# A change to a kernel

A Trainium2 kernel in Tile for eight cores. Each change is traced through the code before it is run; then its result is given, and at the end why.

## The inputs

From the reference program:

~~~python
D_MODEL = 1024
BATCH = 1
SEQ = 1024
DEPTH = 2
MIX_WIDTH = D_MODEL
POOL_WIDTH = D_MODEL // 4
SG_WIDTH = D_MODEL // 4
SB_WIDTH = D_MODEL // 2
POOL_WINDOWS = (2, 4, 8, 16)
N_POOL_GROUPS = len(POOL_WINDOWS)
POOL_GW = POOL_WIDTH // N_POOL_GROUPS
CHUNK = 128
SG_HEADS = 4
SG_HD = SG_WIDTH // SG_HEADS
SB_HD = 64
SB_HEADS = SB_WIDTH // SB_HD
Q_BLOCK = 128
IN_COLS = POOL_WIDTH + 2 * SG_WIDTH + 3 * SB_WIDTH
D_FF = 4 * D_MODEL
EPS = 1e-6
kernel_name = "hybrid_pool_sgmlp_stickbreak_block"
_drawn_inputs = setup_float32
def setup_float32(seed: int = 0) -> dict:
    key = jax.random.key(0)
    ks = jax.random.split(key, 16)
    f32 = jnp.float32
    nrm = lambda k, shape, s: jax.random.normal(k, shape, f32) * s
    return {
        "x": jax.random.normal(ks[0], (BATCH, SEQ, D_MODEL), f32),
        "norm1": 1.0 + nrm(ks[1], (DEPTH, D_MODEL), 0.02),
        "w_in": nrm(ks[2], (DEPTH, D_MODEL, IN_COLS), D_MODEL ** -0.5),
        "pool_w": nrm(ks[3], (DEPTH, N_POOL_GROUPS, POOL_GW, POOL_GW), POOL_GW ** -0.5),
        "pool_scale": 1.0 + nrm(ks[4], (DEPTH, POOL_WIDTH), 0.02),
        "sg_norm": 1.0 + nrm(ks[5], (DEPTH, SG_WIDTH), 0.02),
        "sg_w": nrm(ks[6], (DEPTH, SG_HEADS, CHUNK, CHUNK), 0.5 * CHUNK ** -0.5),
        "sg_b": 1.0 + nrm(ks[7], (DEPTH, SG_HEADS, CHUNK), 0.1),
        "w_out": nrm(ks[8], (DEPTH, MIX_WIDTH, D_MODEL), MIX_WIDTH ** -0.5),
        "norm2": 1.0 + nrm(ks[9], (DEPTH, D_MODEL), 0.02),
        "w_up": nrm(ks[10], (DEPTH, D_MODEL, D_FF), D_MODEL ** -0.5),
        "w_down": nrm(ks[11], (DEPTH, D_FF, D_MODEL), 0.5 * D_FF ** -0.5),
        "final_norm": 1.0 + nrm(ks[12], (D_MODEL,), 0.02),
    }
def setup_float32(seed=0):
    import zlib
    import numpy as np
    out = dict(_drawn_inputs(seed))
    spreads = {}
    factors = {'norm1': 3.154, 'pool_scale': 6.15, 'sg_norm': 8.0, 'norm2': 4.087, 'final_norm': 2.892}
    for name, (base, spread) in spreads.items():
        noise = np.random.default_rng([zlib.crc32(name.encode()), seed]).standard_normal(out[name].shape)
        drawn = base * np.exp(spread * noise) if base else spread * noise
        out[name] = __import__('jax').numpy.asarray(drawn.astype(out[name].dtype))
    for name, factor in factors.items():
        out[name] = (out[name] * factor).astype(out[name].dtype)
    return out
def setup_inputs():
    return {k: jnp.asarray(v).astype(jnp.bfloat16) for k, v in setup_float32(0).items()}
~~~

## The kernel

This version passes the check below. Lines that stand in the diff are not repeated here, as marked.

~~~python
import numpy as np
import ml_dtypes
import concourse.bass as bass
from concourse import mybir
from concourse.masks import make_identity
from contextlib import ExitStack
A = mybir.ActivationFunctionType
O = mybir.AluOpType
BF = mybir.dt.bfloat16
F32 = mybir.dt.float32
I32 = mybir.dt.int32
G = [list(range(8))]
D = 1024
EPS = 1e-6
POOL_W = (2, 4, 8, 16)
RSQRT_MAGIC = 0x5F3759DF
def input_shard_spec():
    c = ("core_a", "core_b", "hbm")
    return {
        "w_up": (None, None, c),
        "w_down": (None, c, None),
        "sg_w": (None, None, "hbm", None),
        "sg_b": (None, None, "hbm"),
    }
def _tables():
    tab = np.zeros((8, 128, 516), np.float32)
    s = np.concatenate([np.arange(64), np.arange(-32, 0)])[:, None]
    t = np.arange(64)[None, :]
    for c in range(8):
        for h in range(2):
            for i, w in enumerate(POOL_W):
                cnt = np.minimum(t + 64 * c + 512 * h + 1, w)
                tab[c, 0:96, 256 * h + 64 * i:256 * h + 64 * i + 64] = ((t - s >= 0) & (t - s < w)) / cnt - (t == s)
        tab[c, :, 512] = c % 2
        tab[c, :, 513] = 1 - c % 2
        tab[c, :, 514] = (np.arange(128) // 64) == c % 2
    return tab.astype(ml_dtypes.bfloat16).reshape(8 * 128, 516)
def kernel(tc, ins, outs):
    nc = tc.nc
    out = outs[0]
    tab_d = nc.inline_tensor(_tables(), name="tab")
    pid = nc.sync.partition_id()
    vpid = nc.vector.partition_id()
    with ExitStack() as st:
        cst = st.enter_context(tc.sbuf_pool(name="cst", bufs=1))
        wp = st.enter_context(tc.sbuf_pool(name="wp", bufs=1))
# ... lines 47 to 57 stand in the diff
        r0 = 0
        for nm, n in (("norm1", 16), ("norm2", 16), ("pool_scale", 4)):
# ... lines 60 to 92 stand in the diff
        nc.gpsimd.memset(dmask[:], 0.0)
        nc.gpsimd.affine_select(out=dmask[:], in_=dmask[:], compare_op=O.is_ge, fill=-30000.0,
                                base=-1, pattern=[[-1, 128]], channel_multiplier=1)
        zeros = cst.tile([128, 1], BF, name="zeros")
# ... lines 97 to 102 stand in the diff
        p = ps("t", BF)
        for k in range(8):
            nc.tensor.transpose(p[:, 128 * k:128 * k + 128], x0[:, 128 * k:128 * k + 128], ident[:])
        for h in range(2):
            nc.vector.tensor_copy(xT[h][:], p[:].rearrange("p (k t) -> p k t", k=8)[:, :, 64 * h:64 * h + 64])
        p = ps("s", BF)
        nc.tensor.transpose(p[:, 0:44], vecs[:], ident[0:44, 0:44])
        vT = cst.tile([128, 44], F32, name="vT")
        nc.vector.tensor_copy(vT[:], p[:, 0:44])
        g1 = [vT[:, 8 * l:8 * l + 8] for l in range(2)]
        g2 = [vT[:, 16 + 8 * l:24 + 8 * l] for l in range(2)]
        psc = [vT[:, 32 + 2 * l:34 + 2 * l] for l in range(2)]
        gf = vT[:, 36:44]
        par = cst.tile([128, 4], F32, name="par")
        nc.vector.tensor_copy(par[:], tab[:, 512:516])
        gsg, pw, sgb, sgT = [], [], [], []
        def small_params(l):
            t = cst.tile([64, 256], BF, name=f"gsg{l}")
            nc.scalar.dma_start(out=t[:], in_=ins["sg_norm"][l:l + 1, :].broadcast_to([64, 256]))
            gsg.append(t)
            t = cst.tile([128, 2, 128], BF, name=f"pw{l}")
            nc.vector.memset(t[:], 0.0)
            for e in range(2):
                nc.scalar.dma_start(out=t[64 * e:64 * e + 64, :, 64 * e:64 * e + 64],
                                    in_=ins["pool_w"][l].rearrange("(j e) c d -> e c j d", e=2)[e])
            pw.append(t)
            t = cst.tile([128, 2, 64], BF, name=f"sgb{l}")
            for e in range(2):
                nc.scalar.dma_start(out=t[64 * e:64 * e + 64, :, :],
                                    in_=ins["sg_b"][l].rearrange("(j e) t -> e j t", e=2)[e].unsqueeze(0).broadcast_to([64, 2, 64]))
            sgb.append(t)
            raw = cst.tile([64, 4, 128], BF, name=f"sgw{l}", tag="sgw")
            nc.scalar.dma_start(out=raw[:], in_=ins["sg_w"][l].rearrange("h t s -> t h s"))
            cat = cst.tile([64, 4, 128], BF, name=f"sgc{l}", tag="sgc")
            tmp = cst.tile([64, 4, 64], BF, name=f"sgx{l}", tag="sgx")
            nc.vector.tensor_scalar(out=tmp[:], in0=raw[:, :, 0:64], scalar1=par[0:64, 1:2], scalar2=None, op0=O.mult)
            nc.vector.scalar_tensor_tensor(out=cat[:, :, 0:64], in0=raw[:, :, 64:128], scalar=par[0:64, 0:1], in1=tmp[:],
                                           op0=O.mult, op1=O.add)
            nc.vector.tensor_scalar(out=cat[:, :, 64:128], in0=raw[:, :, 0:64], scalar1=par[0:64, 0:1], scalar2=None, op0=O.mult)
            nc.gpsimd.affine_select(out=cat[:, :, 0:64], in_=cat[:, :, 0:64], compare_op=O.is_ge, fill=0.0, base=0,
                                    pattern=[[0, 4], [-1, 64]], channel_multiplier=1)
            p = ps("s", BF)
            for h in range(4):
                nc.tensor.transpose(p[:, 64 * h:64 * h + 64], cat[:, h, :], ident[0:64, 0:64])
            t = cst.tile([128, 4, 64], BF, name=f"sgT{l}")
# ... lines 148 to 295 stand in the diff
                a = st_[i]
# ... lines 297 to 420 stand in the diff
~~~

## The check

Each version is built for the chip and then run in the instruction-level simulator with its race detector on. The run must end, and the outputs must be finite and agree with the reference within bounds. A version can fail by a data race, a semaphore race, a deadlock, NaN or inf, wrong values, a read of memory that it has not written, or a refusal by the build. The simulator fills memory that was never written with NaN and refuses most reads of bytes that still belong to an earlier tile. Tile gives a tile its slot at its first write; tiles of one tag take their slots in the order in which the code first writes them, while other ready work may be reordered; a deadlock over slots is found when the kernel is built.

## Change 1, to the kernel above

~~~diff
--- before.py
+++ after.py
@@ -47,11 +47,11 @@
         sb = st.enter_context(tc.sbuf_pool(name="sb", bufs=2))
         at = st.enter_context(tc.sbuf_pool(name="at", bufs=3))
         pp = st.enter_context(tc.psum_pool(name="pp", bufs=1))
-        banks = {"f": 3, "z": 2, "t": 1, "s": 2}
+        banks = {"f": 2, "z": 2, "t": 1, "s": 3}
         def ps(tag, dtype=F32):
             n = 512 if dtype == F32 else 1024
             return pp.tile([128, n], dtype, tag=tag, name="ps_" + tag, bufs=banks[tag])
-        x0 = cst.tile([128, D], BF, name="x0")
+        x0 = sb.tile([128, D], BF, name="x0", tag="fo", bufs=1)
         for h in range(2):
             nc.sync.dma_start(out=x0[64 * h:64 * h + 64, :], in_=ins["x"][0][bass.ds(pid * 64 + 512 * h, 64), :])
         vecs = cst.tile([44, 128], BF, name="vecs")
@@ -60,33 +60,34 @@
             nc.scalar.dma_start(out=vecs[r0:r0 + n, :], in_=ins[nm][:, :].flatten().rearrange("(k p) -> k p", p=128))
             r0 += n
         nc.scalar.dma_start(out=vecs[36:44, :], in_=ins["final_norm"][:].rearrange("(k p) -> k p", p=128))
-        def load_w1(l):
-            w = {}
-            src = ins["w_in"][l].rearrange("(k p) c -> p k c", p=128)
-            for nm, parts in (("q", ((768, 512),)), ("k", ((1280, 512),)), ("v", ((1792, 512),)),
-                              ("va", ((512, 256), (0, 256))), ("u", ((256, 256),))):
-                t = wp.tile([128, 8, sum(n for _, n in parts)], BF, name="w" + nm)
-                o = 0
-                for c0, n in parts:
-                    for k0 in range(0, 8, 4):
-                        nc.sync.dma_start(out=t[:, k0:k0 + 4, o:o + n], in_=src[:, k0:k0 + 4, c0:c0 + n])
-                    o += n
-                w[nm] = t
-            return w
-        def load_w2(l):
-            w = {}
-            for nm, src, kk in (("o", "w_out", 8), ("up", "w_up", 8), ("dn", "w_down", 4)):
-                s = ins[src][l].rearrange("(k p) c -> p k c", p=128)
-                t = wp.tile([128, kk, s.shape[2]], BF, name="w" + nm)
-                step = kk // 4 if nm == "o" else kk // 2
+        SYNC = mybir.DependencyInfo(mybir.DependencyClass.Sync, mybir.DependencyReason.DATA)
+        W = [{}, {}]
+        PARTS = {"q": ("w_in", ((768, 512),), 2), "k": ("w_in", ((1280, 512),), 2), "v": ("w_in", ((1792, 512),), 2),
+                 "va": ("w_in", ((512, 256), (0, 256)), 4), "u": ("w_in", ((256, 256),), 4),
+                 "o": ("w_out", ((0, 1024),), 1), "up": ("w_up", ((0, 512),), 2), "dn": ("w_down", ((0, 1024),), 1)}
+        def load(l, nm, dep=None):
+            src, parts, step = PARTS[nm]
+            s = ins[src][l].rearrange("(k p) c -> p k c", p=128)
+            kk = s.shape[1]
+            t = wp.tile([128, kk, sum(n for _, n in parts)], BF, name="w" + nm)
+            o = 0
+            for c0, n in parts:
                 for k0 in range(0, kk, step):
-                    nc.sync.dma_start(out=t[:, k0:k0 + step, :], in_=s[:, k0:k0 + step, :])
-                w[nm] = t
-            return w
-        W = [load_w1(0)]
+                    d = nc.sync.dma_start(out=t[:, k0:k0 + step, o:o + n], in_=s[:, k0:k0 + step, c0:c0 + n])
+                    if last[0] is not None:
+                        tc.add_manual_dep(d.ins, last[0].ins.name, SYNC)
+                    if (c0, k0 + step) == (parts[-1][0], kk):
+                        W[l][nm] = t
+                    yield
+                o += n
+        def loads(l, names):
+            for nm in names:
+                yield from load(l, nm)
+        last = [None]
+        for _ in loads(0, ("q", "k", "v")):
+            pass
         tab = cst.tile([128, 516], BF, name="tab_s")
         nc.scalar.dma_start(out=tab[:], in_=tab_d[bass.ds(nc.scalar.partition_id() * 128, 128), :])
-        W[0].update(load_w2(0))
         ident = cst.tile([128, 128], BF, name="ident")
         make_identity(nc, ident[:])
         dmask = cst.tile([128, 128], BF, name="dmask")
@@ -97,6 +98,15 @@
         nc.gpsimd.memset(zeros[:], 0.0)
         onesD = cst.tile([128, 128], BF, name="onesD")
         nc.vector.memset(onesD[:], 1.0 / D)
+        eps = []
+        for i, v in enumerate((EPS, EPS - float(ml_dtypes.bfloat16(EPS)))):
+            t = cst.tile([1, 128], BF, name=f"eps{i}")
+            nc.vector.memset(t[:], v)
+            eps.append(t)
+        one = cst.tile([1, 64], BF, name="one")
+        nc.vector.memset(one[:], 1.0)
+        onef = cst.tile([1, 1], F32, name="onef")
+        nc.vector.memset(onef[:], 1.0)
         mhalf = cst.tile([128, 1], F32, name="mhalf")
         nc.vector.memset(mhalf[:], -0.5)
         xT = [cst.tile([128, 8, 64], F32, name=f"xT{h}") for h in range(2)]
@@ -148,148 +158,191 @@
             nc.vector.tensor_copy(t[:].rearrange("p a b -> p (a b)"), p[:, 0:256])
             sgT.append(t)
         S = {}
+        CHAIN, SIDE, FILL = 0, 1, 2
+        def mm(*args, **kw):
+            last[0] = nc.tensor.matmul(*args, **kw)
         def bc(ap, n):
             return ap.unsqueeze(2).broadcast_to([128, 8, n])
-        def norm(H, g, nm, dtype=BF):
+        def pre(H, g, nm):
+            xg = sb.tile([128, 8, 64], BF, name="xg" + nm)
+            nc.vector.tensor_tensor(out=xg[:], in0=xT[H][:], in1=bc(g, 64), op=O.mult)
             sq = sb.tile([128, 8, 64], BF, name="sq")
             nc.scalar.activation(out=sq[:], in_=xT[H][:], func=A.Square)
+            return xg, sq
+        def stats(sq, nm):
             p = ps("s")
             for k in range(8):
-                nc.tensor.matmul(p[:, 0:64], lhsT=onesD[:], rhs=sq[:, k, :], start=(k == 0), stop=(k == 7))
-            xg = sb.tile([128, 8, 64], F32, name="xg")
-            nc.vector.tensor_tensor(out=xg[:], in0=xT[H][:], in1=bc(g, 64), op=O.mult)
-            ms = sb.tile([128, 64], F32, name="ms")
-            nc.vector.tensor_scalar(out=ms[:], in0=p[:, 0:64], scalar1=EPS, scalar2=None, op0=O.add)
-            yi = sb.tile([128, 64], I32, name="yi")
-            nc.vector.tensor_scalar(out=yi[:], in0=ms[:].bitcast(I32), scalar1=1, scalar2=None, op0=O.logical_shift_right)
+                mm(p[:, 0:64], lhsT=onesD[:], rhs=sq[:, k, :], start=(k == 0), stop=False)
+            for i in range(2):
+                mm(p[:, 0:64], lhsT=eps[i][:], rhs=one[:], start=False, stop=(i == 1))
             y = sb.tile([128, 64], F32, name="y")
-            nc.vector.tensor_scalar(out=y[:].bitcast(I32), in0=yi[:], scalar1=-1.0, scalar2=float(RSQRT_MAGIC), op0=O.mult, op1=O.add)
-            for it in range(3):
+            nc.vector.tensor_scalar(out=y[:].bitcast(I32), in0=p[:, 0:64].bitcast(I32), scalar1=-0.5, scalar2=float(RSQRT_MAGIC),
+                                    op0=O.mult, op1=O.add)
+            for it in range(2):
                 a = sb.tile([128, 64], F32, name="nwa")
                 nc.vector.tensor_tensor(out=a[:], in0=y[:], in1=y[:], op=O.mult)
-                nc.vector.scalar_tensor_tensor(out=a[:], in0=a[:], scalar=-0.5, in1=ms[:], op0=O.mult, op1=O.mult)
-                y2 = sb.tile([128, 64], F32, name="nwy")
+                nc.vector.scalar_tensor_tensor(out=a[:], in0=a[:], scalar=-0.5, in1=p[:, 0:64], op0=O.mult, op1=O.mult)
+                y2 = sb.tile([128, 64], F32, name="nwy" + (nm if it else ""))
                 nc.vector.scalar_tensor_tensor(out=y2[:], in0=a[:], scalar=1.5, in1=y[:], op0=O.add, op1=O.mult)
                 y = y2
-            hT = sb.tile([128, 8, 64], dtype, name="hT" + nm, tag="hT1" if nm == "f" else "hT" + nm)
-            nc.vector.tensor_tensor(out=hT[:], in0=xg[:], in1=y[:].unsqueeze(1).broadcast_to([128, 8, 64]), op=O.mult)
-            return hT
+            return y
+        def column(r, nm):
+            p = ps("s")
+            mm(p[0:64, 0:1], lhsT=r[0:1, :], rhs=onef[:], start=True, stop=True)
+            c = sb.tile([64, 1], F32, name="col" + nm)
+            nc.vector.tensor_copy(c[:], p[0:64, 0:1])
+            return c
         def L1(l, H):
             w = W[l]
-            hT = norm(H, g1[l], "1")
+            while "v" not in w:
+                yield 0, 0.3, CHAIN
+            hT, sq = pre(H, g1[l], "1")
+            yield 0, 0.7, CHAIN
+            r = stats(sq, "1")
             src = sb.tile([64, 3, 8, 64], BF, name="src")
-            p1, p2 = ps("s"), ps("s")
-            for c, nm in enumerate("qkv"):
-                p = (p1, p1, p2)[c]
+            p1 = ps("s")
+            for c, nm in enumerate("qk"):
                 for j in range(4):
-                    o = p[:, 256 * (c % 2) + 64 * j:256 * (c % 2) + 64 * j + 64]
                     for k in range(8):
-                        nc.tensor.matmul(o, lhsT=w[nm][:, k, 128 * j:128 * j + 128], rhs=hT[:, k, :], start=(k == 0), stop=(k == 7))
-                if c == 0:
-                    continue
+                        mm(p1[:, 256 * c + 64 * j:256 * c + 64 * j + 64], lhsT=w[nm][:, k, 128 * j:128 * j + 128], rhs=hT[:, k, :],
+                           start=(k == 0), stop=(k == 7))
+            p2 = ps("s")
+            for j in range(4):
+                for k in range(8):
+                    mm(p2[:, 64 * j:64 * j + 64], lhsT=w["v"][:, k, 128 * j:128 * j + 128], rhs=hT[:, k, :],
+                       start=(k == 0), stop=(k == 7))
+            for p, c0, n in ((p1, 0, 2), (p2, 2, 1)):
                 for e in range(2):
-                    cc = slice(0, 2) if c == 1 else slice(2, 3)
-                    n = 2 if c == 1 else 1
-                    dst = src[:, cc].rearrange("p c (j e) t -> p c j e t", e=2)[:, :, :, e, :]
-                    s = p[64 * e:64 * e + 64, 0:256 * n].rearrange("p (c j t) -> p c j t", c=n, j=4)
-                    (nc.scalar.copy if e else nc.vector.tensor_copy)(dst, s)
-            qkv = sb.tile([64, 3, 8, 64], BF, name=f"qkv{H}", bufs=1)
+                    dst = src[:, c0:c0 + n].rearrange("p c (j e) t -> p (c j) e t", e=2)[:, :, e, :]
+                    nc.vector.tensor_tensor(out=dst, in0=p[64 * e:64 * e + 64, 0:256 * n].rearrange("p (a t) -> p a t", t=64),
+                                            in1=r[64 * e:64 * e + 64, :].unsqueeze(1).broadcast_to([64, 4 * n, 64]), op=O.mult)
+            qkv = sb.tile([64, 3, 8, 64], BF, name=f"qkv{H}", bufs=2 - H)
             with tc.collective(replica_groups=G, shared_outs=[qkv[:]], sems=1, stream=f"s{H}") as cc:
                 n = cc.remote_dma_broadcast_einops(qkv[:], src[:], remote_sem=cc.sems[0], rearrange="R p c S f -> S p c R f")
                 cc.wait_inc(cc.sems[0], n, acquire=[qkv[:]])
+            S["qkv", l, H] = qkv
+            streams.append(Stream(gate(l, H, hT, r), SIDE, now[0]))
+            yield 3.5, 4.5, CHAIN
+        def gelu(t, shape, nm):
+            C3 = 0.044715
+            a = sb.tile(shape, F32, name="ga" + nm, bufs=1)
+            nc.scalar.activation(out=a[:], in_=t[:], func=A.Square)
+            nc.vector.scalar_tensor_tensor(out=a[:], in0=a[:], scalar=1.0 / C3, in1=t[:], op0=O.add, op1=O.mult)
+            nc.scalar.activation(out=a[:], in_=a[:], func=A.Sigmoid, scale=2 * (2 / np.pi) ** 0.5 * C3)
+            z = sb.tile(shape, F32, name="gz" + nm)
+            nc.vector.tensor_tensor(out=z[:], in0=a[:], in1=t[:], op=O.mult)
+            return z
+        def gate(l, H, hT, r):
+            w = W[l]
+            while "u" not in w:
+                yield 0, 0.5, SIDE
+            rc = column(r, "1")
             p = ps("s")
             for k in range(8):
-                nc.tensor.matmul(p[0:64, :], lhsT=hT[:, k, :], rhs=w["va"][:, k, :], start=(k == 0), stop=(k == 7))
-            zv = sb.tile([64, 256], F32, name="zv")
-            nc.scalar.activation(out=zv[:], in_=p[0:64, 0:256], func=A.Gelu_apprx_tanh)
+                mm(p[0:64, :], lhsT=hT[:, k, :], rhs=w["va"][:, k, :], start=(k == 0), stop=(k == 7))
+            zn = sb.tile([64, 256], F32, name="zn", bufs=1)
+            nc.scalar.mul(zn[:], p[0:64, 0:256], rc[:])
             acat = sb.tile([96, 256], BF, name="acat")
             vs = sb.tile([96, 256], BF, name="vs")
-            nc.vector.tensor_copy(acat[0:64, :], p[0:64, 256:512])
-            nc.vector.tensor_copy(vs[64:96, :], p[32:64, 256:512])
-            p = ps("s")
+            nc.scalar.mul(acat[0:64, :], p[0:64, 256:512], rc[:])
+            nc.vector.tensor_copy(vs[64:96, :], acat[32:64, :])
+            pu = ps("s")
             for j in range(2):
                 for k in range(8):
-                    nc.tensor.matmul(p[:, 64 * j:64 * j + 64], lhsT=w["u"][:, k, 128 * j:128 * j + 128], rhs=hT[:, k, :],
-                                     start=(k == 0), stop=(k == 7))
-            uT = sb.tile([128, 2, 64], F32, name="uT")
-            nc.scalar.activation(out=uT[:].rearrange("p a b -> p (a b)"), in_=p[:, 0:128], func=A.Gelu_apprx_tanh)
+                    mm(pu[:, 64 * j:64 * j + 64], lhsT=w["u"][:, k, 128 * j:128 * j + 128], rhs=hT[:, k, :],
+                       start=(k == 0), stop=(k == 7))
+            un = sb.tile([128, 2, 64], F32, name="un", bufs=1)
+            nc.vector.tensor_tensor(out=un[:], in0=pu[:, 0:128].rearrange("p (j t) -> p j t", j=2),
+                                    in1=r[:].unsqueeze(1).broadcast_to([128, 2, 64]), op=O.mult)
+            zv = gelu(zn, [64, 256], "v")
+            uT = gelu(un, [128, 2, 64], "u")
+            yield 3.0, 2.0, SIDE
             ms = sb.tile([64, 1], F32, name="msg")
-            jk = sb.tile([64, 256], F32, name="jk")
+            jk = sb.tile([64, 256], BF, name="jk", bufs=1)
             nc.vector.tensor_tensor_reduce(out=jk[:], in0=zv[:], in1=zv[:], scale=1.0 / 256, scalar=EPS,
                                            op0=O.mult, op1=O.add, accum_out=ms[:])
-            r = sb.tile([64, 1], F32, name="rsg")
-            nc.gpsimd.tensor_tensor(out=r[:], in0=ms[:], in1=mhalf[0:64, :], op=O.pow)
-            nc.vector.scalar_tensor_tensor(out=vs[0:64, :], in0=zv[:], scalar=r[:], in1=gsg[l][:], op0=O.mult, op1=O.mult)
+            rg = sb.tile([64, 1], F32, name="rsg")
+            nc.gpsimd.tensor_tensor(out=rg[:], in0=ms[:], in1=mhalf[0:64, :], op=O.pow)
+            yield 0, 1.0, SIDE
+            nc.vector.scalar_tensor_tensor(out=vs[0:64, :], in0=zv[:], scalar=rg[:], in1=gsg[l][:], op0=O.mult, op1=O.mult)
             vcat = sb.tile([128, 256], BF, name="vcat")
             nc.vector.tensor_copy(vcat[0:64, :], vs[0:64, :])
-            hv = sb.tile([96, 9, 256], BF, name="hv", bufs=1)
+            hv = sb.tile([96, 9, 256], BF, name="hv")
             if H == 0:
                 nc.gpsimd.memset(hv[:, 0, :], 0.0)
             else:
-                nc.vector.tensor_copy(hv[64:96, 0, :], S["hl"][64:96, :])
+                while ("hl", l) not in S:
+                    yield 0, 0.5, SIDE
+                nc.vector.tensor_copy(hv[64:96, 0, :], S["hl", l][64:96, :])
                 nc.gpsimd.memset(hv[0:64, 0, :], 0.0)
-            with tc.collective(replica_groups=G, shared_outs=[hv[:]], sems=1, stream=f"s{H}") as cc:
+            with tc.collective(replica_groups=G, shared_outs=[hv[:]], sems=1, stream=f"g{H}") as cc:
                 n = cc.remote_dma_broadcast_einops(hv[:, 1:9, :], vs[:], remote_sem=cc.sems[0], repeat="R p f -> S p R f")
                 cc.wait_inc(cc.sems[0], n, acquire=[hv[:, 1:9, :]])
+            yield 0, 5.0, SIDE
             nc.vector.tensor_copy(vcat[64:128, :], hv[0:64, bass.ds(vpid, 1), :].rearrange("p a f -> p (a f)"))
             nc.vector.tensor_copy(acat[64:96, :], hv[64:96, bass.ds(vpid, 1), :].rearrange("p a f -> p (a f)"))
             if H == 0:
-                S["hl"] = sb.tile([96, 256], BF, name="hl", bufs=1)
-                nc.vector.tensor_copy(S["hl"][64:96, :], hv[64:96, 8, :])
+                S["hl", l] = sb.tile([96, 256], BF, name="hl", bufs=1)
+                nc.vector.tensor_copy(S["hl", l][64:96, :], hv[64:96, 8, :])
+            yield 0, 0.8, SIDE
             yT = sb.tile([128, 4, 64], BF, name="yT")
             p = ps("s")
+            for g in range(4):
+                mm(p[64 * (g % 2):64 * (g % 2) + 64, 64 * (g // 2):64 * (g // 2) + 64],
+                   lhsT=acat[:, 64 * g:64 * g + 64], rhs=tab[0:96, 256 * H + 64 * g:256 * H + 64 * g + 64],
+                   start=True, stop=True)
+            dT = sb.tile([128, 2, 64], BF, name="dT")
+            nc.vector.tensor_copy(dT[:].rearrange("p a b -> p (a b)"), p[:, 0:128])
+            p = ps("s")
             for h in range(4):
-                nc.tensor.matmul(p[64 * (h % 2):64 * (h % 2) + 64, 64 * (h // 2):64 * (h // 2) + 64],
-                                 lhsT=vcat[:, 64 * h:64 * h + 64], rhs=sgT[l][:, h, :], start=True, stop=True)
-            sv = sb.tile([128, 2, 64], F32, name="sv")
+                mm(p[64 * (h % 2):64 * (h % 2) + 64, 64 * (h // 2):64 * (h // 2) + 64],
+                   lhsT=vcat[:, 64 * h:64 * h + 64], rhs=sgT[l][:, h, :], start=True, stop=True)
+            sv = sb.tile([128, 2, 64], F32, name="sv", bufs=1)
             nc.vector.tensor_tensor(out=sv[:], in0=p[:, 0:128].rearrange("p (j t) -> p j t", j=2), in1=sgb[l][:], op=O.add)
             nc.vector.tensor_tensor(out=yT[:, 2:4, :], in0=sv[:], in1=uT[:], op=O.mult)
-            p = ps("s")
-            for g in range(4):
-                nc.tensor.matmul(p[64 * (g % 2):64 * (g % 2) + 64, 64 * (g // 2):64 * (g // 2) + 64],
-                                 lhsT=acat[:, 64 * g:64 * g + 64], rhs=tab[0:96, 256 * H + 64 * g:256 * H + 64 * g + 64],
-                                 start=True, stop=True)
-            dT = sb.tile([128, 2, 64], BF, name="dT")
-            nc.vector.tensor_copy(dT[:].rearrange("p a b -> p (a b)"), p[:, 0:128])
+            yield 0.6, 0.6, SIDE
             p = ps("s")
             for j in range(2):
-                nc.tensor.matmul(p[:, 64 * j:64 * j + 64], lhsT=pw[l][:, j, :], rhs=dT[:, j, :], start=True, stop=True)
+                mm(p[:, 64 * j:64 * j + 64], lhsT=pw[l][:, j, :], rhs=dT[:, j, :], start=True, stop=True)
             for j in range(2):
                 nc.vector.tensor_scalar(out=yT[:, j, :], in0=p[:, 64 * j:64 * j + 64], scalar1=psc[l][:, j:j + 1],
                                         scalar2=None, op0=O.mult)
-            S["qkv", H], S["yT", H] = qkv, yT
+            S["yT", l, H] = yT
+            yield 0.1, 0, SIDE
         def AT(l, H):
-            qkv = S["qkv", H]
-            p = ps("s", BF)
+            while ("vg", l, 0) not in S and H == 1:
+                yield 0, 0.5, CHAIN
+            qkv = S["qkv", l, H]
+            p = ps("t", BF)
             for b in range(4):
                 nc.tensor.transpose(p[:, 64 * b:64 * b + 64], qkv[:, 2, 2 * b:2 * b + 2, :].rearrange("p a b -> p (a b)"), ident[0:64, 0:64])
-            vg = sb.tile([128, 4, 2, 64], BF, name=f"vg{H}", bufs=1)
-            nc.vector.tensor_copy(vg[:], p[:, 0:256].rearrange("p (b t) -> p b t", b=4).unsqueeze(2).broadcast_to([128, 4, 2, 64]))
-            S["vg", H] = vg
+            vg = sb.tile([128, 4, 2, 64], BF, name=f"vg{H}", bufs=2 - H)
+            S["vg", l, H] = vg
             ys = sb.tile([128, 8, 64], BF, name="ys")
             st_ = {}
             def s1(i):
-                n = (i + 1) * 128
-                m = at.tile([128, D], F32, name="m")
+                m = at.tile([128, D + 1], F32, name="m")
                 q = qkv[:, 0, 2 * (i % 4):2 * (i % 4) + 2, :].rearrange("p a b -> p (a b)")
-                for hh in range(H + 1):
+                for hh in range(H, -1, -1):
                     w_ = 512 if hh < H else 128 * (i % 4 + 1)
                     p = ps("z")
-                    nc.tensor.matmul(p[:, 0:w_], lhsT=q, rhs=S["qkv", hh][:, 1, 0:w_ // 64, :].rearrange("p a b -> p (a b)"),
-                                     start=True, stop=(hh < H))
+                    mm(p[:, 0:w_], lhsT=q, rhs=S["qkv", l, hh][:, 1, 0:w_ // 64, :].rearrange("p a b -> p (a b)"),
+                       start=True, stop=(hh < H))
                     if hh == H:
-                        nc.tensor.matmul(p[:, w_ - 128:w_], lhsT=ident[:], rhs=dmask[:], start=False, stop=True)
+                        mm(p[:, w_ - 128:w_], lhsT=ident[:], rhs=dmask[:], start=False, stop=True)
                     nc.scalar.activation(out=m[:, 512 * hh:512 * hh + w_], in_=p[:, 0:w_], func=A.Sigmoid, scale=-0.125)
                 st_[i] = m
             def s2(i):
                 n = (i + 1) * 128
                 m = st_[i]
-                P = at.tile([128, D + 1], F32, name="P")
+                P = m
                 nc.gpsimd.memset(P[:, n:n + 1], 1.0)
                 nc.vector.tensor_tensor_scan(out=P[:, 0:n][:, ::-1], data0=m[:, 0:n][:, ::-1], data1=zeros[:].broadcast_to([128, n]),
                                              initial=1.0, op0=O.mult, op1=O.add)
-                a = at.tile([128, D], BF, name="a", bufs=2)
-                nc.gpsimd.tensor_tensor(out=a[:, 0:n], in0=P[:, 1:n + 1], in1=P[:, 0:n], op=O.subtract)
+                a = at.tile([128, D], BF, name="a")
+                c = n // 2
+                nc.gpsimd.tensor_tensor(out=a[:, 0:c], in0=P[:, 1:c + 1], in1=P[:, 0:c], op=O.subtract)
+                nc.vector.tensor_tensor(out=a[:, c:n], in0=P[:, c + 1:n + 1], in1=P[:, c:n], op=O.subtract)
                 st_[i] = a
             def s3(i):
                 n = (i + 1) * 128
@@ -297,124 +350,174 @@
                 p = ps("t", BF)
                 for kb in range(i + 1):
                     nc.tensor.transpose(p[:, 128 * kb:128 * kb + 128], a[:, 128 * kb:128 * kb + 128], ident[:])
-                aT = at.tile([128, D], BF, name="aT", bufs=2)
+                aT = at.tile([128, D], BF, name="aT")
                 nc.scalar.copy(aT[:, 0:n], p[:, 0:n])
+                st_[i] = aT
+            def s4(i):
+                aT = st_[i]
                 p = ps("s")
                 for kb in range(i + 1):
-                    nc.tensor.matmul(p[:, 0:128], lhsT=S["vg", kb // 4][:, kb % 4].rearrange("p a b -> p (a b)"),
-                                     rhs=aT[:, 128 * kb:128 * kb + 128], start=(kb == 0), stop=(kb == i))
+                    mm(p[:, 0:128], lhsT=S["vg", l, kb // 4][:, kb % 4].rearrange("p a b -> p (a b)"),
+                       rhs=aT[:, 128 * kb:128 * kb + 128], start=(kb == 0), stop=(kb == i))
                 j = i % 4
                 nc.vector.tensor_scalar(out=ys[:, 2 * j:2 * j + 2, :].rearrange("p a b -> p (a b)"), in0=p[:, 0:128],
                                         scalar1=par[:, 2:3], scalar2=None, op0=O.mult)
             blocks = [4 * H + j for j in (3, 2, 1, 0)]
-            for step in range(6):
+            for step in range(7):
+                pe = 0.2
                 if step < 4:
                     s1(blocks[step])
-                if 1 <= step < 5:
-                    s2(blocks[step - 1])
-                if 2 <= step:
+                    pe += 0.4 * (1 + H)
+                if step == 0:
+                    nc.vector.tensor_copy(vg[:], p[:, 0:256].rearrange("p (b t) -> p b t", b=4).unsqueeze(2).broadcast_to([128, 4, 2, 64]))
+                if step < 4:
+                    s2(blocks[step])
+                if 3 <= step:
+                    s4(blocks[step - 3])
+                    pe += 0.4
+                if 2 <= step < 6:
                     s3(blocks[step - 2])
-            yg = sb.tile([128, 8, 64], BF, name="yg", bufs=1)
+                    pe += 0.5
+                if step < 6:
+                    yield pe, (1.0, 2.0)[H] if step < 5 else 1.0, CHAIN
+            yg = sb.tile([128, 8, 64], BF, name="yg")
             with tc.collective(replica_groups=G, shared_outs=[yg[:]], sems=1, stream=f"s{H}") as cc:
                 n = cc.remote_dma_broadcast_einops(yg[:], ys[:], remote_sem=cc.sems[0], rearrange="R p S f -> S p R f")
                 cc.wait_inc(cc.sems[0], n, acquire=[yg[:]])
+            S["yg", l, H] = yg
+            yield 0.5, 3.5, CHAIN
+        def L2(l, H):
+            while ("yT", l, H) not in S or "o" not in W[l]:
+                yield 0, 0.3, CHAIN
+            w, yT, yg = W[l], S["yT", l, H], S["yg", l, H]
             yp = sb.tile([128, 4, 64], BF, name="yp")
             v = yg[:].rearrange("p (j e) t -> p j e t", e=2)
             nc.vector.tensor_tensor(out=yp[:], in0=v[:, :, 0, :], in1=v[:, :, 1, :], op=O.add)
-            S["yp", H] = yp
-        def L2(l, H):
-            w = W[l]
-            yT, yp = S["yT", H], S["yp", H]
             p = ps("s")
             for b in range(8):
                 for j in range(8):
                     rhs = yT[:, j, :] if j < 4 else yp[:, j - 4, :]
-                    nc.tensor.matmul(p[:, 64 * b:64 * b + 64], lhsT=w["o"][:, j, 128 * b:128 * b + 128], rhs=rhs,
-                                     start=(j == 0), stop=(j == 7))
+                    mm(p[:, 64 * b:64 * b + 64], lhsT=w["o"][:, j, 128 * b:128 * b + 128], rhs=rhs,
+                       start=(j == 0), stop=(j == 7))
             nc.vector.tensor_tensor(out=xT[H][:], in0=xT[H][:], in1=p[:].rearrange("p (b t) -> p b t", b=8), op=O.add)
-            h2 = norm(H, g2[l], "2")
+            h2, sq = pre(H, g2[l], "2")
             hg = sb.tile([128, 8, 8, 64], BF, name="hg", tag=f"hg{H}", bufs=1)
             with tc.collective(replica_groups=G, shared_outs=[hg[:]], sems=1, stream=f"s{H}") as cc:
                 n = cc.remote_dma_broadcast_einops(hg[:].rearrange("p r k t -> p r (k t)"), h2[:].rearrange("p k t -> p (k t)"),
                                                    remote_sem=cc.sems[0], repeat="R p f -> S p R f")
                 cc.wait_inc(cc.sems[0], n, acquire=[hg[:]])
-            S["hg", H] = hg
-        def FF(l, H):
-            w, hg = W[l], S["hg", H]
+            yield 2.1, 1.6, CHAIN
+            r = stats(sq, "2")
+            r2 = sb.tile([128, 64], F32, name="r2")
+            nc.vector.tensor_tensor(out=r2[:], in0=r[:], in1=r[:], op=O.mult)
+            S["r2", H] = r2
+            yield 0.3, 3.0, FILL
+            w = W[l]
+            while ("ff", l, 0) not in S and H == 1 or "dn" not in w:
+                yield 0, 0.5, FILL
             act = sb.tile([128, 4, 512], BF, name="act")
             for m in range(4):
                 p = ps("f")
                 for k in range(8):
-                    nc.tensor.matmul(p[:].rearrange("p (r t) -> p r t", r=8), lhsT=w["up"][:, k, 128 * m:128 * m + 128],
-                                     rhs=hg[:, :, k, :], start=(k == 0), stop=(k == 7))
+                    mm(p[:].rearrange("p (r t) -> p r t", r=8), lhsT=w["up"][:, k, 128 * m:128 * m + 128],
+                       rhs=hg[:, :, k, :], start=(k == 0), stop=(k == 7))
                 rl = at.tile([128, 512], BF, name="rl", bufs=2)
                 nc.scalar.activation(out=rl[:], in_=p[:], func=A.Relu)
                 nc.vector.tensor_tensor(out=act[:, m, :], in0=rl[:], in1=rl[:], op=O.mult)
-            fs = [sb.tile([128, 8, 4, 64], BF, name=f"fs{c}", tag="fs", bufs=3) for c in range(2)]
-            fr = [sb.tile([128, 8, 256], BF, name=f"fr{c}", bufs=1) for c in range(2)]
-            with tc.collective(replica_groups=G, shared_outs=[fr[0][:], fr[1][:]], sems=2, stream=f"s{H}") as cc:
-                ns = []
-                for c in range(2):
-                    for b in range(4):
-                        p = ps("f")
-                        for k in range(4):
-                            nc.tensor.matmul(p[:], lhsT=w["dn"][:, k, 512 * c + 128 * b:512 * c + 128 * b + 128], rhs=act[:, k, :],
-                                             start=(k == 0), stop=(k == 3))
-                        eng = nc.scalar.copy if b % 2 else nc.vector.tensor_copy
-                        eng(fs[c][:, :, b, :], p[:].rearrange("p (r t) -> p r t", r=8))
-                    ns.append(cc.remote_dma_broadcast_einops(fr[c][:], fs[c][:].rearrange("p s b t -> p s (b t)"),
-                                                             remote_sem=cc.sems[c], rearrange="R p S f -> S p R f"))
-                for c in range(2):
-                    cc.wait_inc(cc.sems[c], ns[c], acquire=[fr[c][:]])
-            S["fr", H] = fr
-        def L3(l, H):
-            fr = S["fr", H]
+                yield 2.1, 0 if m < 3 else 0.9, FILL
+            fr = []
+            for c in range(2):
+                f_ = sb.tile([128, 8, 4, 64], BF, name=f"fs{c}", tag="fs", bufs=3)
+                for b in range(4):
+                    p = ps("f")
+                    for k in range(4):
+                        mm(p[:], lhsT=w["dn"][:, k, 512 * c + 128 * b:512 * c + 128 * b + 128], rhs=act[:, k, :],
+                           start=(k == 0), stop=(k == 3))
+                    eng = nc.scalar.copy if b % 2 else nc.vector.tensor_copy
+                    eng(f_[:, :, b, :], p[:].rearrange("p (r t) -> p r t", r=8))
+                    if b < 3:
+                        yield 1.05, 0, FILL
+                t = sb.tile([128, 8, 256], BF, name=f"fr{c}", bufs=1)
+                with tc.collective(replica_groups=G, shared_outs=[t[:]], sems=1, stream=f"s{H}") as cc:
+                    n = cc.remote_dma_broadcast_einops(t[:], f_[:].rearrange("p s b t -> p s (b t)"),
+                                                       remote_sem=cc.sems[0], rearrange="R p S f -> S p R f")
+                    cc.wait_inc(cc.sems[0], n, acquire=[t[:]])
+                fr.append(t)
+                if c == 0:
+                    yield 1.05, 0, FILL
+            S["ff", l, H] = True
+            yield 1.05, 0, CHAIN
             for c in range(2):
                 p = ps("s")
-                for r in range(8):
-                    nc.tensor.matmul(p[:, 0:256], lhsT=ident[:], rhs=fr[c][:, r, :], start=(r == 0), stop=(r == 7))
+                for q in range(8):
+                    mm(p[:, 0:256], lhsT=ident[:], rhs=fr[c][:, q, :], start=(q == 0), stop=(q == 7))
                 x_ = xT[H][:, 4 * c:4 * c + 4, :]
-                nc.vector.tensor_tensor(out=x_, in0=x_, in1=p[:, 0:256].rearrange("p (b t) -> p b t", b=4), op=O.add)
+                d = sb.tile([128, 4, 64], F32, name="d", bufs=1)
+                nc.vector.tensor_tensor(out=d[:], in0=p[:, 0:256].rearrange("p (b t) -> p b t", b=4),
+                                        in1=r2[:].unsqueeze(1).broadcast_to([128, 4, 64]), op=O.mult)
+                nc.vector.tensor_tensor(out=x_, in0=x_, in1=d[:], op=O.add)
+                yield 1.05, (2.5, 0.8)[c], CHAIN
         def FIN(H):
-            oT = norm(H, gf, "f")
+            xg, sq = pre(H, gf, "1")
+            yield 0, 0.7, CHAIN
+            r = stats(sq, "1")
             p = ps("t", BF)
             for k in range(8):
-                nc.tensor.transpose(p[0:64, 128 * k:128 * k + 128], oT[:, k, :], ident[:])
-            fo = sb.tile([64, D], BF, name="fo", tag="xg")
-            nc.vector.tensor_copy(fo[:], p[0:64, :])
+                nc.tensor.transpose(p[0:64, 128 * k:128 * k + 128], xg[:, k, :], ident[:])
+            yield 0.8, 1.0, CHAIN
+            rc = column(r, "f")
+            fo = sb.tile([64, D], BF, name="fo", tag="fo", bufs=1)
+            nc.vector.tensor_scalar(out=fo[:, 0:512], in0=p[0:64, 0:512], scalar1=rc[:], scalar2=None, op0=O.mult)
+            nc.scalar.mul(fo[:, 512:1024], p[0:64, 512:1024], rc[:])
             cols = ((0, 512), (512, 256), (768, 256))
             fg = [sb.tile([64, 8, 512], BF, name="fg0", tag=f"hg{H}", bufs=1)]
             fg += [at.tile([64, 8, 256], BF, name=f"fg{c}", tag="m") for c in (1, 2)]
-            with tc.collective(replica_groups=G, shared_outs=[t[:] for t in fg], sems=3, stream=f"s{H}") as cc:
-                ns = [cc.remote_dma_broadcast_einops(t[:], fo[:, c0:c0 + n], remote_sem=sem, repeat="R p f -> S p R f")
-                      for t, (c0, n), sem in zip(fg, cols, cc.sems)]
-                for t, n, sem in zip(fg, ns, cc.sems):
-                    cc.wait_inc(sem, n, acquire=[t[:]])
             for t, (c0, n) in zip(fg, cols):
+                with tc.collective(replica_groups=G, shared_outs=[t[:]], sems=1, stream=f"s{H}") as cc:
+                    i = cc.remote_dma_broadcast_einops(t[:], fo[:, c0:c0 + n], remote_sem=cc.sems[0], repeat="R p f -> S p R f")
+                    cc.wait_inc(cc.sems[0], i, acquire=[t[:]])
                 nc.sync.dma_start(out=out[0][512 * H:512 * H + 512, c0:c0 + n].rearrange("(r p) f -> p r f", p=64), in_=t[:])
+            yield 0, 0, CHAIN
+        class Stream:
+            def __init__(self, gen, cls, ready):
+                self.gen, self.cls, self.ready = gen, cls, ready
+        now = [0.0]
+        streams = []
+        queue = []
+        def chain(H):
+            for l in range(2):
+                yield from L1(l, H)
+                if (l, H) == (0, 0):
+                    queue.append(loads(0, ("va", "u", "o", "up", "dn")))
+                if (l, H) == (0, 1):
+                    queue.append(loads(1, ("q", "k", "v", "va", "u", "o")))
+                yield from AT(l, H)
+                yield from L2(l, H)
+                if (l, H) == (0, 1):
+                    queue.append(loads(1, ("up", "dn")))
+            yield from FIN(H)
         small_params(0)
-        L1(0, 0)
-        L1(0, 1)
-        AT(0, 0)
-        L2(0, 0)
-        small_params(1)
-        AT(0, 1)
-        W.append(load_w1(1))
-        FF(0, 0)
-        L2(0, 1)
-        L3(0, 0)
-        L1(1, 0)
-        AT(1, 0)
-        FF(0, 1)
-        W[1].update(load_w2(1))
-        L2(1, 0)
-        L3(0, 1)
-        L1(1, 1)
-        AT(1, 1)
-        FF(1, 0)
-        L2(1, 1)
-        L3(1, 0)
-        FIN(0)
-        FF(1, 1)
-        L3(1, 1)
-        FIN(1)
+        with tc.manual_schedule(engines={mybir.EngineType.PE, mybir.EngineType.Activation, mybir.EngineType.DVE}):
+            streams += [Stream(chain(0), CHAIN, 0.0), Stream(chain(1), CHAIN, 3.0)]
+            loaded = 0.0
+            extra = [(6.0, lambda: small_params(1))]
+            while streams:
+                ready = [s for s in streams if s.ready <= now[0] + 0.05]
+                if not ready:
+                    now[0] = min(s.ready for s in streams)
+                    continue
+                s = min(ready, key=lambda s: (s.cls, s.ready))
+                try:
+                    pe, lat, s.cls = next(s.gen)
+                    now[0] += pe
+                    s.ready = now[0] + lat
+                except StopIteration:
+                    streams.remove(s)
+                if extra and now[0] >= extra[0][0]:
+                    extra.pop(0)[1]()
+                while queue and loaded <= now[0]:
+                    try:
+                        next(queue[0])
+                        loaded = max(loaded, now[0] - 2.0) + 0.9
+                    except StopIteration:
+                        queue.pop(0)
~~~

### Trace

1. The diff in order.
- Banks become f 2, z 2, t 1, s 3. `x0` moves to `sb` tag "fo", one slot.
- `load` becomes a generator with manual dependencies on `last[0]`. New `eps`, `one` and `onef`.
- `norm` splits into `pre`, `stats` and `column`, so r is applied after the linear maps.
- L1, gate, AT and L2 (with FF and L3 inside) and FIN become generators. gelu is built from Sigmoid, `P = m`, and a and aT get three slots. hv, qkv0, vg0 and yg get two.
- A host loop fixes the order of PE, ACT and DVE.

2. PSUM space: 2+2+1+3 = 8 banks, the number the Trainium skill gives per partition. SBUF, bytes per partition:
- P frees 3×4100. The old xg, hT1 and hT2 free 10240; ms and yi 1024; jk 1536; sv 512.
- a and aT add 4096; hv, qkv0, vg0 and yg add 4608+3072+1024+1024; xg1 and xg2 add 4096; gelu tiles add a net 3072; nwy1, nwy2, r2 and d add about 2560; the constants under 1 KiB.

The net is below zero, so space does not grow.

3. stats. Eight `onesD` matmuls, then K=1 matmuls of bf16(EPS) and its remainder, make one group: `start=(k == 0)`, last `stop=(i == 1)`. The seed computes MAGIC - bits/2 in fp32, with a rounding grain near 128 in 2^23. Two Newton steps take 3.4% to about 0.2% to about 5e-6. Each Newton op reads only one PSUM tensor (`in1=p[:, 0:64]`), which respects the limit of one PSUM tensor input per VectorE instruction.

4. Does deferring r preserve values? q, k, v: r varies along tokens, the free axis, and `r[64*e:64*e+64]` matches the PSUM partitions. va: `column` computes r[0:1].T @ 1, giving a [64,1] token column. u uses r along the free axis. For the MLP, relu(r z)^2 = r^2 relu(z)^2 with r > 0, and `d` multiplies by r2 on the local 64 tokens. FIN scales rows by `rc`. gelu: 2·sqrt(2/π)·C3·(t²+1/C3)·t is the tanh form's sigmoid argument. All agree.

5. L1 layout: `p (c j) e t` merges c (stride 512) with j (stride 128, four of them), and PSUM column 256c+64j is in the same order. Each group ends before the next one starts in its bank, so clearing bits harms nothing.

6. `P = m`: the scan writes where it reads, element for element in the same reversed order. Column n is set by memset beforehand, and m is 1025 wide. The two subtract halves [0,c) and [c,n) cover a, with operand P[n] = 1.

7. Question: can in-order engines deadlock over a (three slots)? One AT holds three at step 2, and two ATs overlap. The loop's clock gives:
- C0: L1 at 0.7; AT(0,0) steps 0, 1, 2 at 8.7, 10.3, 11.9.
- C1: L1 at 4.9; AT(0,1) step 0 at 13.0.

After that, live: H0 b1, H0 b2, H1 b0. At 14.0 C0 step 3 writes a fourth. DVE stalls, but the PE goes on through s1 (z free), s4 (s free) and the transposes of H0 b1. The t bank's prior reader, the H1 vg copy, precedes the stall on DVE. A slot comes free.

8. Next, at 15.5 gate(0,0) runs. At 18.5 C1 step 1 needs a fourth slot (live H0 b2, b3, H1 b0). The next segment is C0 step 4: PE s4(b1), then s3(b2). aT b1 was copied on ACT earlier, and the s tiles of the gate have readers already issued. H0 b2 is released. At 23.6 C1 step 2 is again fourth, and its own s3(H1 b0) releases one. At 27.1 three are live. In layer 1, AT(1,0) runs at about 82–95 and AT(1,1) from about 112, so they do not overlap. No cycle.

9. Question: FIN yields between its transposes into t and the reads. If AT(1,1) wrote t there, the PE and ACT would lock. FF(1,0) must wait for `"dn" not in w`, and loads(1, up, dn) queue only after L2(0,1), near 103. FF(1,0) therefore starts near 110 and needs 16.8 PE units as FILL, behind AT(1,1)'s CHAIN steps, which finish near 133. FIN(0) comes near 141, when only L2(1,1) remains, which uses s and f. FIN(1) follows FF(1,1). The overlap does not occur.

10. In AT the vg transposes also use t; their copy is issued in step 0 before any yield. The `p` there is AT's own, since s1's `p` is local to s1.

11. Weights have one slot. wo for layer 1 waits for L2(0,1)'s matmuls, issued near 43, while L2(1,0) comes near 100. va and u wait for gate(0,1), issued near 20, before L1(1,0) near 72. up and dn wait for FF(0,1), already issued. No PE instruction waits on a load that needs a later PE instruction.

12. fr0 and fr1, one slot: H1's FF starts after `S["ff", l, 0]`, and C0's identity matmuls run at about 63 and 68, before H1's sends near 83 and later. FF(1,0) cannot pass FF(0,1) because dn is late. hl, one slot: gate(0,1) reads it near 35, gate(1,0) writes it past 80. sq and xg1 with two slots have at most two live, since yT gates L2. qkv0 and vg0 keep layer 0's copy in a second slot. fo: x0 is read at the start, and FIN(0) and FIN(1) are apart. fg fits: 8192 bytes in hg, 4096 in m's 4100.

13. Operands: Pool touches no PSUM. The fp32 matmul in `column` pairs fp32 with fp32. jk is bf16 but its sum goes to fp32 `ms`. vs[64:96] now copies SBUF partitions 32–63 of acat, written just before. The collective's and manual scheduler's internals are not printed, and the verdict does not guess at them.

14. Weighing: the riskiest places are the fourth a tile during overlapping ATs, closed by `s3(blocks[step - 2])` reaching the PE without needing stalled DVE work, and FIN's held t bank, closed by the wait on dn. No fault is found; the forecast is a pass, with residual doubt about slot ordering.

Verdict before the run: it passes the check (chance of passing: 77 in 100).

### Result

The version passed the check.

## Why change 1 passed

A near version read memory that it had not written, or went out of bounds:

~~~text
concourse.bass_interp.WorkerFailure: Worker process crashed during simulation: 1 (exit code 1), 2 (exit code 1), 3 (exit code 1), 4 (exit code 1), 5 (exit code 1), 7 (exit code 1), 8 (exit code 1)
Worker 1 raised RuntimeError: Attempt to read data for sbuf tensor wu_538 (id: 64) accessed memory that's uninitialized
(The other workers' errors are in this exception's `raised`, and on stderr.)
~~~

From that version to this one:

~~~diff
--- before.py
+++ after.py
@@ -70,5 +70,5 @@
             s = ins[src][l].rearrange("(k p) c -> p k c", p=128)
             kk = s.shape[1]
-            t = W[l][nm] = wp.tile([128, kk, sum(n for _, n in parts)], BF, name="w" + nm)
+            t = wp.tile([128, kk, sum(n for _, n in parts)], BF, name="w" + nm)
             o = 0
             for c0, n in parts:
@@ -77,4 +77,6 @@
                     if last[0] is not None:
                         tc.add_manual_dep(d.ins, last[0].ins.name, SYNC)
+                    if (c0, k0 + step) == (parts[-1][0], kk):
+                        W[l][nm] = t
                     yield
                 o += n
@@ -193,4 +195,6 @@
         def L1(l, H):
             w = W[l]
+            while "v" not in w:
+                yield 0, 0.3, CHAIN
             hT, sq = pre(H, g1[l], "1")
             yield 0, 0.7, CHAIN
~~~

The new schedule could most easily break on a weight that is used before it is loaded. `load` is now a generator that yields after every `nc.sync.dma_start`, and the consumers test only for a name in a dictionary, such as `while "u" not in w`.

This version runs `W[l][nm] = t` only under `if (c0, k0 + step) == (parts[-1][0], kk)`, after the last DMA has been issued. For "u" the pair is (256, 8), the second of two pieces; for "va" it is (0, 8), the fourth of four. Tile orders a read after writes already traced, so a matmul traced later waits for all of them.

The near version ran `t = W[l][nm] = wp.tile(...)` before any DMA. After the first piece of "u", the name was present while k rows 4 to 7 were unwritten. By the loop's clock, that piece falls due at about 10.9 and the second only when `loaded`, about 11.8, is reached. A gate polled in between traces matmuls over all eight k rows. The message names `wu_538` as uninitialized, which fits; the exact poll is likely. The rule comes from the code and the message: the simulator refuses a matmul's read of unwritten weight bytes.

The other tests need only the last name, because the loads run in order: va before u, up before dn.

On a chip. No chip run of this version is shown, and a pass in the simulator leaves that open.

The trace in hindsight. The forecast was right, but the trace never tested the yield inside `load` against the point of publication. Step 11 looked only at slot reuse and later PE work, and step 9 used `"dn" not in w` without asking when the name appears.

One step is false. Step 2 credits the old xg, hT1 and hT2 with 10240 bytes, but two slots each of 2048, 1024 and 1024 bytes make 8192. So about 23.6 KB is freed against about 24.2 KB added: the space grows by some 0.6 KB, against the step's conclusion, and the passing build shows that it still fits. Step 7's times 8.7, 10.3, 11.9 and 13.0 come out again, as does step 8's 18.5 and 23.6. The later times in steps 9, 11 and 12 were not recomputed.

The pass settles the doubts over the fourth `a` tile and FIN's held bank for this schedule. Step 13 left the collective's and manual scheduler's internals open.

To carry over. When a weight load becomes a generator that yields between DMAs, check that the name consumers poll is published only after the last DMA of the tile has been traced, for every part and k step.
